# A change to a kernel

A Trainium2 kernel in raw Bass. Each change is traced through the code before it is run; then its result is given, and at the end why.

## The inputs

From the reference program:

~~~python
D_MODEL = 2048
BATCH = 1
SEQ = 256
DEPTH = 1
DEC_BATCH = 8
DEC_SEQ = 8
PAST_LEN = 2048
PAGE_SIZE = 128
N_BRANCH = 4
MIX_W = D_MODEL // 4
CONV_W = 4
LRU_W = MIX_W
LRU_BLOCKS = 8
LRU_BD = LRU_W // LRU_BLOCKS
LRU_C = 8.0
GM_W = MIX_W
GM_CHUNK = 128
GM_GROUPS = 4
GM_GD = GM_W // GM_GROUPS
RW_W = MIX_W
RW_HD = 64
RW_H = RW_W // RW_HD
RW_DECAY_R = 32
RW_A_R = 32
RW_G_R = 96
RW_P = 3 * RW_W + RW_DECAY_R + RW_A_R + RW_G_R
RW_LN_EPS = 64e-5
ML_W = MIX_W
ML_H = 4
ML_HD = ML_W // ML_H
ML_CHUNK = 64
D_FF = ((8 * D_MODEL + 3 * 256 - 1) // (3 * 256)) * 256
PROJ_SIZES = (LRU_W, LRU_W, GM_W, GM_W, RW_P, ML_W, ML_W, ML_W, ML_H, ML_H, N_BRANCH * D_MODEL)
P_TOTAL = sum(PROJ_SIZES)
N_STATE = 8
kernel_name = 'gated_parallel_recurrent_hybrid_step'
F32 = jnp.float32
~~~

The reference program's inputs, by name, type and shape:

~~~text
x_prompt: float32 [1, 256, 2048]
x_sample: float32 [8, 8, 2048]
state_lru_conv: float32 [1, 8, 3, 512]
state_lru_h: float32 [1, 8, 512]
state_rwkv_shift: float32 [1, 8, 1696]
state_rwkv_wkv: float32 [1, 8, 8, 64, 64]
state_mlstm_conv: float32 [1, 8, 3, 512]
state_mlstm_C: float32 [1, 8, 4, 128, 128]
state_mlstm_n: float32 [1, 8, 4, 128]
state_mlstm_m: float32 [1, 8, 4]
norm_pre_mix: float32 [1, 2048]
norm_post_mix: float32 [1, 2048]
norm_pre_ffn: float32 [1, 2048]
norm_post_ffn: float32 [1, 2048]
w_in: float32 [1, 2048, 13480]
lru_conv_w: float32 [1, 4, 512]
lru_conv_b: float32 [1, 512]
lru_wa: float32 [1, 8, 64, 64]
lru_ba: float32 [1, 512]
lru_wx: float32 [1, 8, 64, 64]
lru_bx: float32 [1, 512]
lru_lambda: float32 [1, 512]
gmlp_ln_g: float32 [1, 512]
gmlp_ln_b: float32 [1, 512]
gmlp_ws: float32 [1, 4, 128, 128]
gmlp_bs: float32 [1, 4, 128]
rwkv_mu: float32 [1, 1696]
rwkv_w0: float32 [1, 512]
rwkv_w2: float32 [1, 32, 512]
rwkv_a0: float32 [1, 512]
rwkv_a2: float32 [1, 32, 512]
rwkv_g2: float32 [1, 96, 512]
rwkv_kk: float32 [1, 512]
rwkv_ka: float32 [1, 512]
rwkv_rk: float32 [1, 8, 64]
rwkv_ln_g: float32 [1, 512]
rwkv_ln_b: float32 [1, 512]
mlstm_conv_w: float32 [1, 4, 512]
mlstm_conv_b: float32 [1, 512]
mlstm_wq: float32 [1, 4, 128, 128]
mlstm_wk: float32 [1, 4, 128, 128]
mlstm_bi: float32 [1, 4]
mlstm_bf: float32 [1, 4]
mlstm_norm_g: float32 [1, 512]
mlstm_skip: float32 [1, 512]
w_branch: float32 [1, 4, 512, 2048]
w_out: float32 [1, 2048, 2048]
w_ff_in: float32 [1, 2048, 11264]
w_ff_out: float32 [1, 5632, 2048]
~~~

## The kernel

This version passes the check below. Parts that the changes do not touch are left out, as marked.

~~~python
from contextlib import ExitStack
import numpy as np
import concourse.bass as bass
from concourse import mybir
F32 = mybir.dt.float32
F32R = mybir.dt.float32r
ALU = mybir.AluOpType
ACT = mybir.ActivationFunctionType
AX = mybir.AxisListType
P = 128
D = 2048
KD = D // P
TP = 256
NS, LS = 8, 8
T = TP + NS * LS
# ... lines 16 to 24 left out
PIECE = 8
RING = 4
AHEAD = 3
AFTER = 5
# ... lines 29 to 33 left out
ZB = {"lx": 0, "lg": 4, "gv": 8, "gu": 12, "low": 16, "mx": 17, "mv": 21, "mo": 25, "r": 29, "k": 33, "v": 37,
      "gd": 41}
# ... lines 36 to 40 left out
FF0 = OUT0 + 2 * KD
FFIN = 4 * HALF
FFOUT = 3 * KD
NPIECES = FF0 + 2 * (FFIN + FFOUT)
OUT_TILES = [8, 8, HALF - 16]
def layout(widths):
    at, n = {}, 0
    for name, w in widths:
        at[name] = (n, w)
# ... lines 50 to 63 left out
OUTS, NOUT = layout([("lconv", C4 * NSEQ * 3), ("lh", C4 * NSEQ), ("mconv", C4 * NSEQ * 3), ("n", 4 * NSEQ),
                     ("m", NSEQ), ("shift", 12 * NSEQ), ("shift_gd", NSEQ), ("shift_low", NSEQ)])
def build(nc, a):
    sems = {}
    ctx = ExitStack()
    with ctx:
        def S(name):
            if name not in sems:
                sems[name] = ctx.enter_context(nc.semaphore(name))
            return sems[name]
# ... lines 74 to 76 left out
        w_hi = sb("w_hi", [P, RING, PIECE * P], F32R)
# ... lines 78 to 92 left out
        small = sb("small", [P, NOUT])
# ... lines 94 to 96 left out
        ARENA = 17720
        arena = sb("arena", [P, ARENA], c=p1)
# ... lines 99 to 105 left out
        banks_g = ctx.enter_context(nc.psum_tensor("banks_g", [P, 4 * 512], F32))
        banks_m = ctx.enter_context(nc.psum_tensor("banks_m", [P, 4 * 512], F32))
        G = [banks_g[:, 512 * i:512 * i + 512] for i in range(4)]
        M = [banks_m[:, 512 * i:512 * i + 512] for i in range(4)]
        class Views:
            def __init__(self, at=0, limit=ARENA):
                self.at, self.limit = at, limit
            def take(self, *shape, parts=P):
                n = int(np.prod(shape))
                v = arena[0:parts, self.at:self.at + n]
                self.at += n
                assert self.at <= self.limit, (self.at, self.limit)
                if len(shape) == 2:
                    v = v.rearrange("p (a b) -> p a b", a=shape[0])
                if len(shape) == 3:
                    v = v.rearrange("p (a b c) -> p a b c", a=shape[0], b=shape[1])
                return v
# ... lines 123 to 144 left out
        b_tok = arena[:, 2 * C4 * PAD3 + C4 * T:2 * C4 * PAD3 + C4 * T + 3 * MIX].rearrange("p (a b) -> p a b", a=3)
# ... lines 146 to 180 left out
        d_rep = [arena[32 * i:32 * i + 4, d_row_at + (4 + i) * T:d_row_at + (5 + i) * T] for i in (1, 2)]
        d_sel = [arena[32 * i:32 * i + 4, d_rc_at:d_rc_at + 4 * P] for i in range(3)]
# ... lines 183 to 188 left out
        d_qs = vd.take(64)
        vc = Views()
        vh = Views(limit=13 * 256)
        (h_N, h_Q, h_F, h_ak, h_rb, h_rk, h_T, h_P2, h_Q2, h_E, h_btok, h_ktok, h_vtok) = [
# ... lines 193 to 199 stand in the diff
        c_gd = vc.take(T, parts=96)
        c_low = vc.take(T, parts=64)
        c_g2 = vc.take(MIX, parts=96)
        c_lora = vc.take(MIX, parts=64)
        c_wend = vc.take(4, 4 + NS)
        c_S = vc.take(4, 64)
        c_Ss = vc.take(4, NS, HD)
        assert vc.at >= vd.at
        c_sh = vc.take(12, NS)
        c_shlow = vc.take(NS, parts=64)
        c_shgd = vc.take(NS, parts=96)
        c_r, c_k, c_v = [vc.take(4, T) for _ in range(3)]
# ... lines 212 to 215 left out
        assert merging.at <= vc.at
        def O(name, parts=P):
            at, n = OUTS[name]
            return small[0:parts, at:at + n]
        zD = a["front_scratch"]
# ... lines 221 to 229 left out
        def planned(b, *key):
            plan[key] = (b, uses[b])
# ... lines 232 to 242 left out
        for h in range(4):
            for b, name in ((0, "D_q"), (1, "D_k"), (2, "D_ktok"), (3, "D_vtok"), (0, "D_Mb"), (1, "D_eb"), (2, "D_sb"),
# ... lines 245 to 248 left out
            planned(2, "D_Cp", h)
# ... lines 250 to 252 left out
        for h in range(4):
            for key in (("C_kk_sum", h), ("C_rk_sum", h)):
                planned(h, *key)
# ... lines 256 to 265 left out
                for h in range(4):
                    planned(2 * ((h + 1) % 2), "C_Ss", h)
        for h in range(4):
            for name in ("C_mean", "C_var", "C_gate"):
# ... lines 270 to 277 stand in the diff
            part[eng](at[name] - back)
        def stored(sp, block):
            part[sp](2 * block + 5 + AFTER)
            for b in range(4):
                n = len(range(b, block + 1, 4))
                if n:
                    sp.wait_ge(S(f"ev_out{b}"), 16 * (n + 1))
        def read(*key):
            return S(f"bank_read{plan[key][0]}")
        def use(*key):
            b, i = plan[key]
            return f"bank_read{b}", i + 1
        def was_read(eng, *key):
            if eng in part:
                part[eng](at[key])
            b, i = plan[key]
            eng.wait_ge(S(f"bank_read{b}"), i + 1)
        def mixers_pe(pe, pieces):
            def fill(name, n):
                at[name] = pieces(n)
            ident, ones = K("ident"), K("ones")
            def bank(*key):
                at[key] = pieces(0)
                b, i = plan[key]
# ... lines 302 to 304 left out
            def filled(mm, *key):
                mm.then_inc(S(f"bank_full{plan[key][0]}"), 1)
            def single(lhs, rhs, *key, parts=P):
                o = bank(*key)
                filled(pe.matmul(o[0:parts, 0:T], lhs, rhs, start=True, stop=True), *key)
            fill("A_conv", 9)
            pe.wait_ge(S("A_weights_in"), 32)
            pe.wait_ge(S("A_conv"), 2 * C4)
            pe.wait_ge(S("norm_std"), NORM["x"])
            for c in range(C4):
                single(a_wa[:, c, :], a_xc[:, c, :], "A_r", c)
            fill("A_r_read", 1)
# ... lines 317 to 329 stand in the diff
                for c in range(C4):
                    mm = pe.transpose(o[0:n, c * P:(c + 1) * P], b_v[:, c, t0:t0 + n], ident)
                filled(mm, "B_turned", t)
            fill("B_tok", 1)
# ... lines 334 to 336 left out
            for c in range(C4):
                f = slice(c * P, (c + 1) * P)
                o = bank("B_s", c)
                pe.matmul(o[:, 0:P], b_tok[:, 0, f], b_ws[:, c, :], start=True, stop=True, skip_group_check=True)
# ... lines 341 to 347 stand in the diff
            for t, (t0, n) in enumerate(token_tiles):
                pe.transpose(o[0:n, 4 * t:4 * t + 4], d_rows[:, 1, t0:t0 + n], K("ident", 4)[:, 0:4])
            filled(pe.matmul(o[:, 16:16 + 4 * NSEQ], K("ones", 4), d_md.rearrange("p a b -> p (a b)"),
                             start=True, stop=True), "D_turned")
            fill("D_conv", 14)
            pe.wait_ge(S("D_silu"), 1)
            for h in range(4):
                fill(("D_wq", h), 3)
# ... lines 356 to 371 left out
                outs = [bank("D_Mb", h), bank("D_eb", h), bank("D_sb", h)]
                filled(pe.matmul(outs[0][:, 0:T], sel[0], d_rows[:, 0, :], start=True, stop=True), "D_Mb", h)
                filled(pe.matmul(outs[1][:, 0:T], sel[1], d_rep[0], start=True, stop=True), "D_eb", h)
                filled(pe.matmul(outs[2][:, 0:64], sel[2], d_rep[1][:, TP:T], start=True, stop=True), "D_sb", h)
                fill(("D_qk_", h), 1)
# ... lines 377 to 383 left out
                fill(("D_num_", h), 2)
                was_read(pe, "D_qk", h)
                was_read(pe, "D_vtok", h)
                was_read(pe, "D_sb", h)
# ... lines 388 to 398 left out
                fill(("D_mean_", h), 1)
                was_read(pe, "D_num", h)
                single(ones, d_h, "D_mean", h)
                fill(("D_sq", h), 1)
                pe.wait_ge(S("D_sq"), h + 1)
                single(ones, d_s, "D_var", h)
                fill(("D_vm", h), 1)
# ... lines 406 to 412 left out
                o = bank("D_Cp", h)
                for t in range(2):
                    pe.matmul(o[:, 0:P + 1], e_ktok[:, t, :], d_vp[:, t, 0:P + 1], start=t == 0, stop=t == 1,
                              skip_group_check=True)
                filled(pe.matmul(o[:, P + 2:P + 2 + NS], e_ktok[0:64, 2, :], d_wm[:, :, h], start=True, stop=True,
                                 skip_group_check=True), "D_Cp", h)
# ... lines 419 to 426 stand in the diff
                outs = [bank("C_lora", what, h) for what in range(2)]
                for what in range(2):
                    r = slice(32 * what, 32 * what + 32)
                    filled(pe.matmul(outs[what][:, 0:T], c_lora[r, h * P:(h + 1) * P], c_low[r, :], start=True,
                                     stop=True), "C_lora", what, h)
            fill("C_kk", 5)
# ... lines 433 to 439 stand in the diff
            fill("C_scaled", 14)
            pe.wait_ge(S("C_scaled"), 1)
            for ch in range(5):
# ... lines 443 to 478 left out
                fill(("C_QI", n), 2)
# ... lines 480 to 483 left out
                fill(("C_2", n), 1)
# ... lines 485 to 489 left out
                fill(("C_4", n), 1)
# ... lines 491 to 493 left out
                if not smp:
                    closed(heads(pair, 1, (of(h_Q2), of(h_P2), 1, 1)), "C_t4")
                    fill(("C_8", n), 1)
                    was_read(pe, "C_t4", n)
                    closed(heads(opened("C_t8"), 0, (of(h_P2), of(h_T), 1, 1)), "C_t8")
                    fill(("C_8t", n), 1)
# ... lines 500 to 503 left out
                    fill(("C_Z", n), 1)
# ... lines 505 to 507 left out
                    fill(("C_Z2", n), 1)
# ... lines 509 to 513 left out
                    fill(("C_R", n), 1)
                    was_read(pe, "C_rhs", n)
                    closed(heads(opened("C_y"), 0, (of(h_T), of(h_P2), 1, 0)), "C_y")
                    fill(("C_Y", n), 1)
# ... lines 518 to 521 left out
                    fill(("C_U", n), 1)
# ... lines 523 to 526 left out
                else:
# ... lines 528 to 539 left out
                    fill(("C_U0", n), 1)
# ... lines 541 to 543 left out
                    fill(("C_R", n), 1)
# ... lines 545 to 555 left out
                    fill(("C_Y", n), 1)
                    was_read(pe, "C_y", n)
                    closed(heads(pair, 0, (of(h_vtok), of(h_rk), 1, 0), (of(h_F), of(h_rb), 1, 0), first=False), "C_o")
                    for h in hs:
                        fill(("C_um", h), 1)
# ... lines 561 to 571 left out
            fill("C_mean", 1)
# ... lines 573 to 575 left out
            fill("C_var", 1)
# ... lines 577 to 579 left out
            for h in hs:
                single(c_g2[:, h * P:(h + 1) * P], c_gd, "C_gate", h)
        def padded(sp, dst, samples, name, sem):
            stored(sp, ZB[name] + 3)
            sp.dma_start(dst[:, :, 3:3 + TP], whole(name)[:, :, 0:TP]).then_inc(sem, 16)
            sp.dma_start(samples, whole(name)[:, :, TP:T]).then_inc(sem, 16)
        def whole(name):
            return zD[ZB[name]:ZB[name] + 4].rearrange("c p t -> p c t")
        def mixers_sp(sp):
            def after(*key):
                part[sp](at[key if len(key) > 1 else key[0]] + AFTER)
# ... lines 591 to 597 left out
            stored(sp, ZB["lg"] + 3)
            sp.dma_start(a_gz, whole("lg")).then_inc(S("A_gz_in"), 16)
            stored(sp, ZB["gv"] + 3)
            sp.dma_start(b_v, whole("gv")).then_inc(S("B_v_in"), 16)
            stored(sp, ZB["gu"] + 3)
# ... lines 603 to 606 left out
            after("A_tail")
            sp.wait_ge(S("y_lo_made"), C4)
            low = zD[ZB["low"]]
            stored(sp, ZB["low"])
            sp.dma_start(d_rows[:, 0, :], low[64:68, :]).then_inc(S("D_rows_in"), 16)
            sp.dma_start(d_rows[:, 1, :], low[96:100, :]).then_inc(S("D_rows_in"), 16)
# ... lines 613 to 629 left out
            stored(sp, ZB["mo"] + 3)
# ... lines 631 to 633 left out
            for h in range(4):
                if h in features:
                    name, dst = features[h]
                    stored(sp, ZB[name] + 3)
                    sp.dma_start(dst, whole(name)).then_inc(S(f"C_{name}_in"), 16)
                if h < 3:
                    after("D_ktok", h)
                    for name in ("D_q", "D_k", "D_ktok"):
# ... lines 642 to 648 stand in the diff
                sp.wait_ge(S("D_Cp"), h + 1)
                sp.dma_start(a["mCp"][:, h], e_vtok[:, 0, 0:P]).then_inc(S("D_out"), 16)
                if h < 3:
                    sp.wait_ge(S("D_out"), 32 * (h + 1))
                    sp.dma_start(d_C, a["ml_C"][:, h + 1]).then_inc(S("D_C_in"), 16)
# ... lines 654 to 666 stand in the diff
            for c in range(C4):
                full(act, "A_r", c)
                sc.activation(a_r[:, c, :], M[c][:, 0:T], ACT.Sigmoid, bias=V("ba", c)).then_inc(read("A_r", c), 1)
            for c in range(C4):
                full(act, "A_i", c)
                sc.activation(a_i[:, c, :], M[c][:, 0:T], ACT.Sigmoid, bias=V("bx", c)).then_inc(read("A_i", c), 1)
            act.wait_ge(S("A_soft"), 1)
# ... lines 674 to 681 stand in the diff
            upto(act, "A_tail", 1)
            act.wait_ge(S("A_gz_in"), 16)
            sc.activation(a_gz, a_gz, ACT.Gelu_apprx_tanh).then_inc(S("A_gelu"), 1)
# ... lines 685 to 690 stand in the diff
            upto(act, "B_in")
            full(act, "B_var")
            sc.activation(b_std, M[1][:, 0:T], ACT.Sqrt, scale=1.0 / MIX, bias=V("eps5")).then_inc(read("B_var"), 1)
            for t, (n, bank) in enumerate(((P, 2), (P, 3), (64, 0))):
# ... lines 695 to 703 left out
            upto(act, "D_rows", 8)
            act.wait_ge(S("D_abs"), 1)
            sc.activation(d_rows[:, 4, :], d_rows[:, 3, :], ACT.Exp, scale=-1.0).then_inc(S("D_exp"), 1)
            upto(act, "D_rows", 1)
# ... lines 708 to 717 left out
            upto(act, "D_conv", 2)
            upto(act, "D_conv")
            act.wait_ge(S("D_conv"), 2 * C4)
            sc.activation(d_c, d_c, ACT.Silu).then_inc(S("D_silu"), 1)
            for h in range(4):
# ... lines 723 to 726 left out
                full(act, "D_eb", h)
                sc.activation(e_em, M[1][:, 0:T], ACT.Copy).then_inc(read("D_eb", h), 1)
# ... lines 729 to 732 left out
                was_read(act, "D_Mb", h)
                sc.activation(e_E[:, 0:384], e_E[:, 0:384], ACT.Exp, scale=-1.0).then_inc(S("D_Eexp"), 1)
                sc.activation(e_E[0:64, 384:448], e_E[0:64, 384:448], ACT.Exp, scale=-1.0).then_inc(S("D_Eexp"), 1)
                full(act, "D_var", h)
                sc.activation(d_s, M[3][:, 0:T], ACT.Sqrt, scale=1.0 / P, bias=V("eps6")).then_inc(read("D_var", h), 1)
                act.wait_ge(S("D_y"), h + 1)
# ... lines 739 to 745 stand in the diff
            upto(act, "C_low")
            for h in range(4):
                for what, dst, bias in ((0, c_w, "w0"), (1, c_a, "a0")):
                    full(act, "C_lora", what, h)
# ... lines 750 to 754 left out
            upto(act, "C_rk", 2)
# ... lines 756 to 762 left out
            upto(act, "end")
# ... lines 764 to 770 left out
        def mixers_dve(dve, link, sync):
# ... lines 772 to 824 left out
            upto(dve, "A_conv", 5)
# ... lines 826 to 829 left out
            upto(dve, "A_conv")
# ... lines 831 to 833 left out
            upto(dve, "A_tail", 4)
# ... lines 835 to 840 left out
            upto(dve, "A_tail", 2)
# ... lines 842 to 853 left out
            upto(dve, "A_tail")
# ... lines 855 to 858 left out
            upto(dve, "B_in")
# ... lines 860 to 866 left out
            tt(b_ws, b_ws, bc(K("maskD")[:, 0:P], 1, C4), ALU.mult).then_inc(S("B_masked"), 1)
            tt(b_wss, b_wss, bc(K("maskS", 64), 1, C4), ALU.mult).then_inc(S("B_masked"), 1)
            was_read(dve, "B_var")
            link(v.reciprocal(b_std, b_std)); sync()
            link(tt(b_v, b_v, bc(b_std, 1, C4), ALU.mult)); sync()
            for c in range(C4):
                ts(b_v[:, c, :], b_v[:, c, :], V("ln_g", c), V("ln_b", c), ALU.mult, ALU.add).then_inc(S("B_v"), 1)
            dve.wait_ge(S("B_gelu_u"), 1)
            for c in range(C4):
                full(dve, "B_s", c)
                tt(b_q[:, c, :], M[c][:, 0:T], b_bias[:, c, :], ALU.add).then_inc(read("B_s", c), 1)
            for c in range(C4):
                was_read(dve, "B_s", c)
                tt(b_q[:, c, :], b_q[:, c, :], b_u[:, c, :], ALU.mult).then_inc(S("B_y"), 1)
# ... lines 881 to 893 left out
            upto(dve, "D_rows", 8)
            dve.wait_ge(S("D_exp"), 1)
            softplus_of(rf, r4, r2, r3, r5, r6, 1)
            upto(dve, "D_rows", 4)
# ... lines 898 to 911 left out
            put(tt(d_md, bc(d_mend, 2, 4), bc(K("ident", 4)[:, 0:4], 1, NSEQ), ALU.mult), "D_rows", 1)
# ... lines 913 to 923 left out
            upto(dve, "D_conv", 10)
# ... lines 925 to 929 left out
            upto(dve, "D_conv")
# ... lines 931 to 936 left out
            for h in range(4):
                tok = lambda bank: M[bank][:, 0:TP].rearrange("p (t e) -> p t e", t=2)
                if h:
                    dve.wait_ge(S("D_out"), 32 * h)
# ... lines 941 to 946 left out
                full(dve, "D_Mb", h)
# ... lines 948 to 950 left out
                ts(e_E[0:64, 384:448], M[0][0:64, TP:T], g3[0:64, 2, h:h + 1], 0.0, ALU.subtract, ALU.max).then_inc(read("D_Mb", h), 1)
                full(dve, "D_sb", h)
                was_read(dve, "D_q", h)
                put(tt(d_qs, e_q[:, TP:T], M[2][:, 0:64], ALU.mult), *use("D_sb", h))
# ... lines 955 to 962 left out
                was_read(dve, "D_Mb", h)
# ... lines 964 to 970 left out
                was_read(dve, "D_eb", h)
# ... lines 972 to 995 left out
                full(dve, "D_Cp", h)
                v.tensor_copy(e_vtok[:, 0, 0:P], M[2][:, 0:P]).then_inc(S("D_Cp"), 1)
# ... lines 998 to 1000 left out
                tt(on[:, h, 1:], d_n[:, h, :], M[2][:, P + 2:P + 2 + NS], ALU.add).then_inc(read("D_Cp", h), 1)
# ... lines 1002 to 1004 left out
            def mix_in(z, d, mu, state, shift_out, name):
                link(v.tensor_copy(shift_out[:, :, 0:1], z[:, :, TP - 1:TP]))
                link(v.tensor_copy(shift_out[:, :, 1:], seq_ends(z)))
                link(tt(d[:, :, 1:T], z[:, :, 0:T - 1], z[:, :, 1:T], ALU.subtract))
                link(ts(d[:, :, 0:1], z[:, :, 0:1], -1.0, None, ALU.mult)); sync()
                link(tt(seq_starts(d), state, seq_starts(z), ALU.subtract)); sync()
# ... lines 1011 to 1017 stand in the diff
                upto(dve, "C_low", back)
                dve.wait_ge(S(f"C_{name}_in"), 16)
                mix_in(z.unsqueeze(1), d.unsqueeze(1), V(mu, parts=parts), state.unsqueeze(1),
                       O(f"shift_{name}", parts).unsqueeze(1), f"C_mixed_{name}")
            sh = O("shift").rearrange("p (c s) -> p c s", c=12)
            for x, z, name, back in ((1, c_k, "k", 4), (0, c_r, "r", 2), (2, c_v, "v", 0)):
                upto(dve, "C_low", back)
                dve.wait_ge(S(f"C_{name}_in"), 16)
                mix_in(z, c_d, V(f"mu_{name}", 0, 4), c_sh[:, 4 * x:4 * x + 4, :], sh[:, 4 * x:4 * x + 4, :],
                       f"C_mixed_{name}")
# ... lines 1028 to 1033 stand in the diff
                                     ALU.add).then_inc(S("C_scan"), 1)
            for h in range(4):
                was_read(dve, "C_lora", 1, h)
                was_read(dve, "C_kk_sum", h)
# ... lines 1038 to 1042 left out
            upto(dve, "C_rk", 3)
            link(tt(c_rk, c_r, c_k, ALU.mult)); sync()
            put(tt(c_rk, c_rk, vb4("rk"), ALU.mult), "C_rk", 1)
            upto(dve, "C_scaled", 6)
# ... lines 1047 to 1050 left out
            upto(dve, "C_scaled", 4)
# ... lines 1052 to 1058 left out
            upto(dve, "C_scaled", 1)
# ... lines 1060 to 1069 left out
            for ch in range(5):
                n = ch
                smp = ch == 4
                def made(key, slot, slots=1):
                    both_banks = banks_m[:, 512 * plan[key][0]:512 * plan[key][0] + 1024].rearrange("p (r c) -> p r c", r=2)
# ... lines 1075 to 1079 left out
                def masked(dst, key, slot, mask):
                    return tt(split(dst), made(key, slot, dst.shape[1] // 4), like(dst, mask), ALU.mult)
                def copied(dst, key, slot):
                    return v.tensor_copy(split(dst), made(key, slot, dst.shape[1] // 4))
                def added(dst, key, slot):
                    return tt(split(dst), split(dst), made(key, slot), ALU.add)
# ... lines 1086 to 1165 left out
            upto(dve, "end", 6)
# ... lines 1167 to 1169 left out
            upto(dve, "end", 3)
            link(tt(c_t, c_t, vb4("rln_b"), ALU.add)); sync()
            link(tt(c_t, c_t, c_rk, ALU.add)); sync()
            upto(dve, "end")
# ... lines 1174 to 1189 left out
        LEAD = 16
# ... lines 1191 to 1205 left out
        def branches_out(eng, n):
            for b in range(4):
                if n % 2:
                    eng.wait_ge(S(f"evac_m{b}"), n // 2 + 2)
                else:
                    eng.wait_ge(S(f"evac{b}"), use_pass[b] + n // 2 + 2)
# ... lines 1212 to 1216 left out
        def phases():
# ... lines 1218 to 1220 left out
            for h in range(2):
                yield f"in{h}", FF0 + h * (FFIN + FFOUT), HALF // 2, [8] * 8
                yield f"ff{h}", FF0 + h * (FFIN + FFOUT) + FFIN, 4, OUT_TILES * 4
        tiles_of = {}
        for _, base, turns, pat in phases():
# ... lines 1226 to 1229 left out
        def _(pool):
            nc.gpsimd.nop().then_inc(S("w_lo_made"), RING)
            for name, base, turns, pat in phases():
                with pool.Fori(0, turns) as i:
                    for q, tiles in enumerate(pat):
                        n = tiles * P
                        pool.wait_ge(S("w_hi_made"), i * len(pat) + (base + q + 1))
                        for c0, c1 in ((0, n // 2), (n // 2, n)):
                            low = nc.gpsimd.tensor_tensor(w_lo[:, q % RING, c0:c1], w_raw[:, q % RING, c0:c1],
                                                          w_hi[:, q % RING, c0:c1].bitcast(F32), ALU.subtract)
                        low.then_inc(S("w_lo_made"), 1)
# ... lines 1241 to 1249 left out
        def _(pe):
# ... lines 1251 to 1254 left out
            def products(p, q, b, tiles, hi, lo, k0, first, last, halves_made=None, banks=G):
                pe.wait_ge(S("w_lo_made"), p + (RING + 1))
                for k in range(tiles):
                    if halves_made:
                        pe.wait_ge(S(halves_made), k0 + k + 1)
                    wh = w_hi[:, q % RING, k * P:(k + 1) * P]
# ... lines 1261 to 1296 left out
                with pe.Fori(0, turns) as i:
                    for j in range(4):
                        block, b = p0 // 2 + j, (p0 // 2 + j) % 4
                        front_block(i + block // 4, b, i * 8 + (p0 + 2 * j))
# ... lines 1301 to 1308 stand in the diff
                first_product(w_hi[:, 0], x_hi, tile, start=tile[0] == 0)
            pe.wait_ge(S("x_lo_made"), 2)
            for tile in first_tiles(0):
                first_product(w_hi[:, 0], x_lo, tile)
            pe.wait_ge(S("w_lo_made"), RING + 1)
# ... lines 1314 to 1316 left out
            for p in range(1, 8):
                pe.wait_ge(S("w_lo_made"), p + (RING + 1))
                for tile in first_tiles(p):
                    pe.wait_ge(S("x_lo_made"), tile[0] + 1)
                    first_product(w_hi[:, p % RING], x_hi, tile)
                    first_product(w_hi[:, p % RING], x_lo, tile)
# ... lines 1323 to 1326 left out
            for block in range(4, LEAD // 2):
# ... lines 1328 to 1334 left out
            front_done = [LEAD]
            def pieces(n):
                for p in range(front_done[0], min(front_done[0] + n, NFRONT)):
                    front_block(p // 8, p // 2 % 4, p - p % 2, (p % 2,))
                    front_done[0] = p + 1
                return front_done[0]
# ... lines 1341 to 1345 left out
            with pe.Fori(0, KD // 2) as i:
                for j in range(2):
                    for half in range(2):
                        q = 2 * j + half
                        pe.wait_ge(S("w_lo_made"), i * 4 + (PASS0 + q + RING + 1))
                        for b in (2 * half, 2 * half + 1):
# ... lines 1352 to 1355 left out
                            for k in range(4):
                                c = (4 * (b % 2) + k) * P
                                wh, wl = w_hi[:, q, c:c + P], w_lo[:, q, c:c + P]
                                out, y = (G if j == 0 else M)[b][:, 0:T], 4 * b + k
# ... lines 1360 to 1371 left out
            sum_by_token("mix_sq", "mix_added")
            spread("mix", M[0:1])
            for h in range(2):
                base = FF0 + h * (FFIN + FFOUT)
# ... lines 1376 to 1381 stand in the diff
                        for k in sorted({tile[0] for tile in tiles}):
                            row = [(G[b][:, 0:T], slice(t * P, t * P + P)) for kt, b, t in tiles if kt == k]
                            pe.wait_ge(S("x2_hi_made"), k + 1)
                            for out, cols in row:
                                pe.matmul(out, w_hi[:, p % RING, cols], x_hi[:, k, :], start=k == 0, stop=False)
                                pe.matmul(out, w_lo[:, p % RING, cols], x_hi[:, k, :], start=False, stop=False)
                            pe.wait_ge(S("x2_lo_made"), k + 1)
                            for out, cols in row:
                                mm = pe.matmul(out, w_hi[:, p % RING, cols], x_lo[:, k, :], start=False, stop=k == KD - 1)
                        mm.then_inc(S("w_used"), 1)
                    pe.wait_ge(S("x2_kept"), KD)
                    for b in (1, 2):
                        for half in range(2):
                            p = FF0 + 6 + 2 * b + half
                            products(p, p % RING, b, 8, x_hi, x_lo, 8 * half, half == 0, half == 1, banks=M)
                            if p == FF0 + 8:
                                sum_squares("x2")
                    for b in (2, 3):
                        p = FF0 + 8 + 2 * b
# ... lines 1401 to 1414 left out
            spread("ff", (M[0], G[3]))
        @block.sync
        def _(sp):
            def load(p, q, src):
                sp.wait_ge(S("w_lo_made"), p + 1)
# ... lines 1420 to 1423 left out
            def first_load(p):
                src, n = first_source(p)
                sp.wait_ge(S("w_lo_made"), p + 1)
# ... lines 1427 to 1434 left out
            front_done = [8]
            def front_sp(level):
                for p in range(front_done[0], min(level, NFRONT)):
                    load(p, p % RING, a["w_f"][p // 2, :, (p % 2) * 1024:(p % 2) * 1024 + 1024])
                front_done[0] = max(front_done[0], min(level, NFRONT))
            part[sp] = front_sp
            front_sp(LEAD - 4)
# ... lines 1442 to 1447 left out
            def gates(n):
                if n >= 4:
                    branches_out(sp, n - 4)
                sp.dma_start(g_in[:, n % 4, :, :], zD[NZ + 4 * n:NZ + 4 * n + 4].rearrange("b p t -> p b t")
# ... lines 1452 to 1473 left out
            for p in range(8):
                src, n = first_ff(p)
                sp.wait_ge(S("w_lo_made"), FF0 + p + 1)
                sp.dma_start(w_raw[:, p % RING, :].rearrange("p (b n) -> p b n", b=n), src
                             ).then_inc(S(f"w_raw_in{p % RING}"), 16)
            for h in range(2):
                with sp.Fori(1 - h, TURNS) as i:
                    for q in range(8):
                        load(i * 8 + (FF0 + h * (FFIN + FFOUT) + q), q,
                             one(a["w_fi"][bass.ds(i * 4 + (h * HALF * 2 + q // 2), 1), :, (q % 2) * 1024:(q % 2) * 1024 + 1024]))
                with sp.Fori(0, 4) as i:
                    for q in range(12):
                        c0 = sum(OUT_TILES[:q % 3]) * P
                        load(i * 12 + (FF0 + h * (FFIN + FFOUT) + FFIN + q), q,
# ... lines 1488 to 1493 left out
        def _(act):
            def run(base, turns, pat, tasks, done=0):
                n = len(pat)
                def turn(i, last):
                    for q in range(n):
                        ahead = q + AHEAD
                        if last:
                            p = base + (turns - 1) * n + ahead
                            if p < NPIECES:
                                split_at(p, ahead, tiles_of[p], None, None)
                        else:
                            split_at(base + ahead, ahead, pat[ahead % n], i, n)
                        if q in tasks:
                            tasks[q](i)
                def split_at(p0, q, tiles, i, n):
# ... lines 1509 to 1512 left out
                    nc.scalar.activation(w_hi[:, slot, 0:tiles * P], w_raw[:, slot, 0:tiles * P],
# ... lines 1514 to 1530 left out
            act.wait_ge(S("dve_order"), 1)
            nc.scalar.activation(ev[:, 0, 0:1], small[:, 0:1], ACT.Copy)
            act.wait_ge(S("vec_in"), 16)
            def first_split(p):
                act.wait_ge(S(f"w_raw_in{p % RING}"), 16 * (p // RING + 1))
                act.wait_ge(S("w_used"), p + 1)
                nc.scalar.activation(w_hi[:, p % RING, :], w_raw[:, p % RING, :], ACT.Copy).then_inc(S("w_hi_made"), 1)
# ... lines 1538 to 1566 left out
            def front_out(use, b, row, gates):
# ... lines 1568 to 1571 left out
                act.dma_start(zD[row].rearrange("a p n -> (a p) n"), ev[:, b, :]).then_inc(S(f"ev_out{b}"), 16)
# ... lines 1573 to 1582 left out
            def store_blocks(upto):
                for block in range(stored_blocks[0], upto):
                    front_out(block // 4, block % 4, slice(block, block + 1), block >= NZ)
                stored_blocks[0] = max(stored_blocks[0], upto)
            for p in range(8, LEAD):
                first_split(p + AHEAD)
                if p == 8:
                    store_blocks(2)
# ... lines 1591 to 1607 stand in the diff
                front_turns(at["end"], (NFRONT - at["end"]) // 8, True)
            def high_merged(n):
                act.wait_ge(S("g_sum"), n + 1)
                nc.scalar.activation(x_hi[:, n, :], g_t[:, n % 2, 0, :], ACT.Copy).then_inc(S("m_hi_made"), 1)
            for p in range(PASS0, OUT0):
# ... lines 1613 to 1615 left out
                nc.scalar.activation(w_hi[:, q % RING, :], w_raw[:, q % RING, :], ACT.Copy).then_inc(S("w_hi_made"), 1)
# ... lines 1617 to 1619 left out
            def out_square(b):
                def task(i):
# ... lines 1622 to 1625 left out
                    nc.scalar.activation(term[:, b % 2, :], G[b][:, 0:T], ACT.Square).then_inc(S("mix_sq"), 1)
                return task
            run(OUT0, KD // 4, [8] * 8, {4 + b: out_square(b) for b in range(4)})
            def ff_split(n):
                p = FF0 + n
                act.wait_ge(S(f"w_raw_in{p % RING}"), 16 * (p // RING + 1))
                act.wait_ge(S("w_used"), p + 1)
                nc.scalar.activation(w_hi[:, p % RING, :], w_raw[:, p % RING, :], ACT.Copy).then_inc(S("w_hi_made"), 1)
# ... lines 1634 to 1645 left out
            for h in range(2):
# ... lines 1647 to 1657 left out
                base = FF0 + h * (FFIN + FFOUT)
# ... lines 1659 to 1685 left out
            for p in range(NPIECES - FFOUT + AHEAD, NPIECES):
# ... lines 1687 to 1689 left out
                nc.scalar.activation(w_hi[:, p % RING, 0:n], w_raw[:, p % RING, 0:n], ACT.Copy).then_inc(S("w_hi_made"), 1)
# ... lines 1691 to 1698 left out
            nc.scalar.activation(rstd[:, :], G[3][:, 0:T], ACT.Copy).then_inc(S("rstd_kept"), 1)
# ... lines 1700 to 1703 left out
            act.dma_start(a["small"], small[:, :]).then_inc(S("small_out"), 16)
# ... lines 1705 to 1707 left out
        def _(dve):
            count = [0]
            def link(ins):
                count[0] += 1
                ins.then_inc(S("dve_order"), 1)
            def sync():
                dve.wait_ge(S("dve_order"), count[0])
# ... lines 1715 to 1724 left out
            link(v.memset(small[:, :], 0.0))
# ... lines 1726 to 1745 left out
            def front_evac(use, b, p, bank=None):
                multiplied(p)
                dve.wait_ge(S(f"ev_out{b}"), use * 16 + 16)
                v.tensor_tensor(ev[:, b, :], (G[b] if bank is None else bank)[:, 0:T], rstd[:, :],
# ... lines 1750 to 1755 left out
            for block in range(LEAD // 2):
                front_evac(block // 4, block % 4, 2 * block + 1 if block >= 4 else 6 + block // 2,
                           M[SPARE[block]] if block in SPARE else None)
            front_done = [LEAD]
            def front_dve(level):
                for p in range(front_done[0], level):
                    if p % 2:
                        front_evac(p // 8, p // 2 % 4, p)
                front_done[0] = max(front_done[0], level)
            part[dve] = front_dve
# ... lines 1766 to 1773 left out
            for n in range(KD):
                gt = g_t[:, n % 2]
                dve.wait_ge(S(f"g_in{n % 4}"), 16 * (n // 4) + 16)
                for b in range(4):
                    if b % 2 == 0:
                        multiplied(PASS0 + 2 * n + b // 2)
                    v.tensor_tensor(gt[:, b, :], (M if n % 2 else G)[b][:, 0:T], g_in[:, n % 4, b, :],
# ... lines 1781 to 1794 left out
            with dve.Fori(0, KD // 4) as i:
                for b in range(4):
# ... lines 1797 to 1799 left out
                    v.tensor_copy(row, G[b][:, 0:T].unsqueeze(1)).then_inc(S(f"evac{b}"), 1)
# ... lines 1801 to 1811 left out
            def low(k):
# ... lines 1813 to 1817 left out
            for k in range(KD):
                dve.wait_ge(S("rows_scaled"), k + 1)
                v.tensor_tensor(slots[k], slots[k], xres[:, k, :], ALU.add).then_inc(S("x2_made"), 1)
                if k:
                    low(k - 1)
                if k + 2 < KD:
                    scaled(k + 2)
            low(KD - 1)
# ... lines 1826 to 1848 left out
            pair_evac(0, G[0], G[1], FF0 + 6, FF0 + 6, "evac0", "evac1")
            pair_evac(1, G[2], G[3], FF0 + 7, FF0 + 7, "evac2", "evac3")
            pair_gated(0, "evac1", use_ff[0][1] + 2)
            pair_gated(1, "evac3", use_ff[0][3] + 2)
            pair_evac(2, M[1], M[2], FF0 + 9, FF0 + 11, "evac_m1", "evac_m2")
            pair_gated(2, "evac_m2", KD // 2 + 2)
            pair_evac(3, G[2], G[3], FF0 + 13, FF0 + 15, "evac2", "evac3")
            pair_gated(3, "evac3", use_ff[0][3] + 3)
            v.memset(ssum2[:, :], 0.0).then_inc(S("ff_added"), 1)
            for h in range(2):
                base = FF0 + h * (FFIN + FFOUT)
                with dve.Fori(2 - 2 * h, TURNS) as i:
                    for j in range(2):
# ... lines 1862 to 1864 left out
                        v.tensor_tensor(gate[:, j, :], G[2 * j][:, 0:T], rstd[:, :], ALU.mult).then_inc(S(f"evac{2 * j}"), 1)
                        multiplied(i * 8 + (base + 4 * j + 3))
                        v.tensor_tensor(term[:, j, :], G[2 * j + 1][:, 0:T], rstd[:, :], ALU.mult).then_inc(S(f"evac{2 * j + 1}"), 1)
# ... lines 1868 to 1877 left out
                with dve.Fori(0, 4) as i:
                    for b in range(4):
# ... lines 1880 to 1883 left out
                        if h == 0:
                            v.tensor_copy(row, G[b][:, 0:T].unsqueeze(1)).then_inc(S(f"evac{b}"), 1)
                        else:
                            v.tensor_tensor(row, row, G[b][:, 0:T].unsqueeze(1), ALU.add).then_inc(S(f"evac{b}"), 1)
# ... lines 1888 to 1908 left out
def kernel(**inp):
# ... lines 1910 to 1919 left out
    def rows(x, at=0):
# ... lines 1921 to 1956 left out
    for n, (at, w) in CON.items():
# ... lines 1958 to 1971 left out
    sizes = [("lx", MIX), ("lg", MIX), ("gu", MIX), ("gv", MIX), ("r", MIX), ("k", MIX), ("v", MIX), ("wd", 32),
             ("ad", 32), ("gd", 96), ("mx", MIX), ("mv", MIX), ("mo", MIX), ("mi", 4), ("mf", 4), ("gate", 4 * D)]
    col, at = {}, 0
# ... lines 1975 to 1978 left out
    for n, b in ZB.items():
        if n in col:
            wz[:, b * P:b * P + col[n].shape[1]] = col[n]
    low = ZB["low"] * P
    for n, o in (("wd", 0), ("ad", 32), ("mi", 64), ("mf", 96)):
        wz[:, low + o:low + o + col[n].shape[1]] = col[n]
# ... lines 1985 to 2023 left out
    outs = {"y": (P, KD, T), "small": (P, NOUT), "gv": (P, C4, NS * LS), "mCp": (P, 4, P), "mCs": (P, 4, NS, P),
# ... lines 2025 to 2031 left out
    ap["front_scratch"] = nc.dram_tensor("front_scratch", (NF, P, T), F32).ap()
# ... lines 2033 to 2036 left out
    def sm(name, *shape, parts=P):
        at, w = OUTS[name]
        return o["small"][:parts, at:at + w].reshape((parts,) + shape)
# ... lines 2040 to 2059 left out
~~~

## The check

Each version is built for the chip and then run in the instruction-level simulator with its race detector on. The run must end, and the outputs must be finite and agree with the reference within bounds. A version can fail by a data race, a semaphore race, a deadlock, NaN or inf, wrong values, a read of memory that it has not written, or a refusal by the build. The simulator fills memory that was never written with NaN and refuses most reads of bytes that still belong to an earlier tile.

## Change 1, to the kernel above

~~~diff
--- before.py
+++ after.py
@@ -193,7 +193,7 @@
             vh.take(4, 64) for _ in range(13)]
         h_masked = arena[:, 4 * 256:6 * 256].rearrange("p (h e) -> p h e", e=64)
         h_turned = arena[:, 10 * 256:13 * 256].rearrange("p (h e) -> p h e", e=64)
-        c_d = vc.take(4, T)
+        c_d = arena[:, 1414:1414 + 4 * T].rearrange("p (a b) -> p a b", a=4)
         c_d96 = arena[0:96, 0:T]
         vc.at = vh.limit
         c_w, c_a, c_kk, c_t, c_rk = [vc.take(4, T) for _ in range(5)]
@@ -270,8 +270,11 @@
                 planned(h, name, h)
         at = {}
         part = {}
+        ahead = {}
         def full(eng, *key):
             part[eng](at[key])
+            if eng in ahead:
+                ahead[eng](at[key] + 1)
             b, i = plan[key]
             eng.wait_ge(S(f"bank_full{b}"), i + 1)
         def upto(eng, name, back=0):
@@ -317,13 +320,13 @@
             for c in range(C4):
                 single(a_wx[:, c, :], a_xc[:, c, :], "A_i", c)
             fill("A_tail", 5)
-            fill("B_in", 3)
+            fill("B_in", 6)
             pe.wait_ge(S("B_added"), 1)
             single(ones, b_q[:, 0, :], "B_sum")
             fill("B_sq", 2)
             pe.wait_ge(S("B_added"), 2)
             single(ones, b_q[:, 0, :], "B_var")
-            fill("B_v", 2)
+            fill("B_v", 3)
             pe.wait_ge(S("B_v"), C4)
             for t, (t0, n) in enumerate(((0, P), (P, P), (TP, 64))):
                 o = bank("B_turned", t)
@@ -341,7 +344,7 @@
                 pe.matmul(o[:, P:TP], b_tok[:, 1, f], b_ws[:, c, :], start=True, stop=True, skip_group_check=True)
                 filled(pe.matmul(o[:, TP:T], b_tok[0:64, 2, f], b_wss[:, c, :], start=True, stop=True,
                                  skip_group_check=True), "B_s", c)
-            fill("D_rows", 9)
+            fill("D_rows", 10)
             pe.wait_ge(S("D_rows"), 1)
             token_tiles = ((0, P), (P, P), (TP, 64))
             o = bank("D_turned")
@@ -419,8 +422,9 @@
             hs = range(4)
             both = (slice(0, 64), slice(64, P))
             ident2 = K("ident2")
-            fill("C_low", 8)
+            fill("C_low", 9)
             pe.wait_ge(S("C_low"), 2)
+            pe.wait_ge(S("C_lora_in"), 32)
             for h in hs:
                 if h == 2:
                     fill("C_decays", 3)
@@ -433,7 +437,7 @@
             pe.wait_ge(S("C_kk_sq"), 1)
             for h in hs:
                 single(K("ones2"), c_rk[:, h, :], "C_kk_sum", h)
-            fill("C_rk", 5)
+            fill("C_rk", 6)
             pe.wait_ge(S("C_rk"), 1)
             for h in hs:
                 single(K("ones2"), c_rk[:, h, :], "C_rk_sum", h)
@@ -642,7 +646,16 @@
                         was_read(sp, name, h)
                     sp.dma_start(d_wq, a["ml_wq"][h + 1]).then_inc(S("D_wq_in"), 16)
                     sp.dma_start(d_wk, a["ml_wk"][h + 1]).then_inc(S("D_wq_in"), 16)
+                if h == 3:
+                    part[sp](at[("D_sb", h)] + AFTER)
+                    for name in ("D_Mb", "D_eb", "D_sb"):
+                        was_read(sp, name, h)
+                    sp.dma_start(c_low, zD[ZB["low"]][0:64, :]).then_inc(S("C_low_in"), 16)
+                    stored(sp, ZB["gd"])
+                    sp.dma_start(c_gd, zD[ZB["gd"]][0:96, :]).then_inc(S("C_gd_in"), 16)
                 after("D_Cp", h)
+                if h == 3:
+                    part[sp](at[("D_Cp", h)] + AFTER + 3)
                 was_read(sp, "D_Cs", h, 0)
                 was_read(sp, "D_Cs", h, 1)
                 sp.dma_start(a["mCs"][:, h], d_C).then_inc(S("D_out"), 16)
@@ -654,13 +667,10 @@
             sp.wait_ge(S("y_lo_made"), 3 * C4)
             was_read(sp, "D_Cp", 3)
             sp.wait_ge(S("D_out"), 128)
-            sp.dma_start(c_low, zD[ZB["low"]][0:64, :]).then_inc(S("C_low_in"), 16)
-            stored(sp, ZB["gd"])
-            sp.dma_start(c_gd, zD[ZB["gd"]][0:96, :]).then_inc(S("C_gd_in"), 16)
             sp.dma_start(c_lora, a["rw_lora"]).then_inc(S("C_lora_in"), 16)
             sp.dma_start(c_g2, a["rw_g2"]).then_inc(S("C_lora_in"), 16)
             sp.dma_start(c_Ss, a["rw_S"]).then_inc(S("C_Ss_in"), 16)
-        def mixers_act(act):
+        def mixers_act(act, front_split):
             sc = nc.scalar
             act.wait_ge(S("A_abs"), 1)
             sc.activation(a_t[:, 1, :], a_t[:, 0, :], ACT.Exp, scale=-1.0).then_inc(S("A_exp"), 1)
@@ -674,8 +684,10 @@
             for c in range(C4):
                 was_read(act, "A_r", c)
                 sc.activation(a_a[:, c, :], a_r[:, c, :], ACT.Exp, scale=a_t[:, 5, c:c + 1]).then_inc(S("A_a"), 1)
+            front_split(at["A_tail"] - 4)
             for c in range(C4):
                 sc.activation(a_r[:, c, :], a_r[:, c, :], ACT.Tanh, scale=a_t[:, 4, c:c + 1]).then_inc(S("A_p"), 1)
+            front_split(at["A_tail"] - 3)
             act.wait_ge(S("A_p"), C4)
             act.wait_ge(S("A_conv"), 2 * C4)
             sc.activation(a_acc[:, :, 0:T], a_r, ACT.Sqrt).then_inc(S("A_root"), 1)
@@ -685,6 +697,7 @@
             act.wait_ge(S("B_v_in"), 16)
             sc.activation(b_v, b_v, ACT.Gelu_apprx_tanh).then_inc(S("B_gelu"), 1)
             upto(act, "A_tail")
+            front_split(at["A_tail"] + 2)
             act.wait_ge(S("A_y"), 1)
             for c in range(C4):
                 sc.activation(y_hi[:, c, :], a_i[:, c, :], ACT.Copy).then_inc(S("y_hi_made"), 1)
@@ -739,7 +752,6 @@
                 sc.activation(y_hi[:, 12 + h, :], d_h, ACT.Copy).then_inc(S("y_hi_made"), 1)
             upto(act, "C_low", 6)
             act.wait_ge(S("C_mixed_low"), 1)
-            act.wait_ge(S("C_lora_in"), 32)
             sc.activation(c_low[0:32, :], c_low[0:32, :], ACT.Tanh).then_inc(S("C_low"), 1)
             act.wait_ge(S("C_mixed_gd"), 1)
             sc.activation(c_gd, c_gd, ACT.Sigmoid).then_inc(S("C_low"), 1)
@@ -1011,7 +1023,6 @@
                 link(tt(d, d, bc(mu, 2, T), ALU.mult)); sync()
                 put(tt(z, z, d, ALU.add), name, 1)
             vb4 = lambda name: bc(V(name, 0, 4), 2, T)
-            dve.wait_ge(S("D_out"), 128)
             dve.wait_ge(S("C_sh_in"), 48)
             for z, d, mu, state, name, parts, back in ((c_low, c_d96[0:64], "mu_low", c_shlow, "low", 64, 7),
                                                        (c_gd, c_d96, "mu_gd", c_shgd, "gd", 96, 6)):
@@ -1028,6 +1039,7 @@
                 if x == 1:
                     link(tt(c_kk, c_k, vb4("kk"), ALU.mult)); sync()
                     put(tt(c_rk, c_kk, c_kk, ALU.mult), "C_kk_sq", 1)
+            dve.wait_ge(S("D_out"), 128)
             for h in range(4):
                 was_read(dve, "C_lora", 0, h)
                 v.tensor_tensor_scan(c_t[:, h, :], gate[:, 0, :], c_w[:, h, :], 0.0, ALU.mult,
@@ -1301,8 +1313,13 @@
             def first_product(w, x, tile, start=False, stop=False):
                 k, b, t = tile
                 return pe.matmul(G[b][:, 0:T], w[:, t * P:t * P + P], x[:, k, :], start=start, stop=stop)
+            def idle_products(lhs, rhs, out, n):
+                for _ in range(n):
+                    pe.matmul(out[:, 0:T], lhs, rhs, start=True, stop=True)
             for b in range(4):
                 pe.wait_ge(S(f"evac{b}"), 1)
+            pe.wait_ge(S("dve_order"), 1)
+            idle_products(small[:, 0:P], small[:, 0:T], M[3], 9)
             pe.wait_ge(S("w_hi_made"), 1)
             pe.wait_ge(S("x_hi_made"), 2)
             for tile in first_tiles(0):
@@ -1376,6 +1393,8 @@
                 if h == 0:
                     for b in range(4):
                         pe.wait_ge(S(f"evac{b}"), use_ff[0][b] + 1)
+                    pe.wait_ge(S("w_lo_made"), FF0 + (RING + 1))
+                    idle_products(w_hi[:, 0, 0:P], w_hi[:, 0, 0:T], G[3], 14)
                     for p in range(8):
                         pe.wait_ge(S("w_lo_made"), FF0 + p + (RING + 1))
                         tiles = first_tiles(p)
@@ -1591,17 +1610,23 @@
                 elif p > 8 and p % 2:
                     store_blocks(p // 2)
             front_done = [LEAD]
-            def front_act(level):
-                for p in range(front_done[0], level):
+            split_done = [LEAD]
+            def front_split(level):
+                for p in range(split_done[0], level):
                     q = p + AHEAD
                     act.wait_ge(S(f"w_raw_in{q % RING}"), 16 * (q // RING + 1))
                     act.wait_ge(S("w_used"), q + 1)
                     nc.scalar.activation(w_hi[:, q % RING, :], w_raw[:, q % RING, :], ACT.Copy).then_inc(S("w_hi_made"), 1)
+                split_done[0] = max(split_done[0], level)
+            def front_act(level):
+                for p in range(front_done[0], level):
+                    front_split(min(p + 2, level))
                     if p % 2:
                         store_blocks(p // 2)
                 front_done[0] = max(front_done[0], level)
             part[act] = front_act
-            mixers_act(act)
+            ahead[act] = front_split
+            mixers_act(act, front_split)
             front_act(at["end"])
             store_blocks(at["end"] // 2)
             if at["end"] < NFRONT:
~~~

### Trace

1. The hunks in order.
- `c_d` moves to arena floats 1414..2693. `c_d96` stays at 0..319.
- `full` gains `ahead[eng](at[key] + 1)`, used for ACT only.
- `fill` counts rise: B_in 3→6, B_v 2→3, D_rows 9→10, C_low 8→9, C_rk 5→6.
- PE takes over the wait `C_lora_in` 32 from ACT.
- SP loads `c_low` and `c_gd` in head 3, after the reads of D_Mb, D_eb and D_sb. The level at D_Cp rises by 3.
- `mixers_act` gets three explicit `front_split` calls.
- DVE waits `D_out` 128 only before the scan, after the `mix_in` calls.
- `idle_products`: 9 into M[3] from `small`, 14 into G[3] from `w_hi` slot 0.
- `front_act` is divided into `front_split` and stores.

2. Arena. `vc.at = vh.limit` resets the cursor to 13*256 = 3328, so dropping the `take` shifts nothing. c_w 3328, c_a 4608, c_kk 5888, c_t 7168, c_rk 8448, c_gd 9728, c_low 10048, c_g2 10368, c_lora 10880, c_wend 11392, c_S 11440, c_Ss 11696, ending at 13744. c_sh and c_r, c_k, c_v follow and end at 17696, under 17720. The assert `vc.at >= vd.at` keeps all D views below 13744, so c_sh, c_r, c_k and c_v cannot alias D views.

3. `ahead`: can ACT wait for a piece that PE cannot finish? `front_split(at+1)` reaches p = at, q = at+3, and waits `w_used >= at+4`. With `w_used` starting RING = 4 ahead, that asks for pieces below at. PE has finished exactly those when it reaches the bank. Raw piece at+3 is needed; an SP `AFTER` of 5 loads through at+4. The margin is one piece, and it closes.

4. Explicit splits, with numbers. LEAD 16, so A_conv = 25, A_r_read = 26, A_tail = 31, B_in = 37. `front_split(27)` has q up to 29 and needs piece 25 used: that is the A_r_read fill. `front_split(28)` has q = 30 and needs piece 26, which follows the A_i products; those need only the A_r reads that ACT has already issued. Raw 30: `stored(sp, ZB["gv"] + 3)` first loads below 2*11+10 = 32 and only then waits for stores.

5. `front_split(33)` after `upto(act, "A_tail")`: q = 35, so piece 31 must be used. PE goes from `fill("A_tail", 5)` into `fill("B_in", 6)` with no mixer wait between. Piece 31 is split already. Raw 35: `stored(sp, ZB["gu"] + 3)` loads below 40 before its wait on block 15. That wait follows `b_v`, whose block 11 is stored by `upto(act, "A_tail", 1)` (level 30, blocks 0..13). Does DVE starve for stores meanwhile? At level 31 it evacuates block 14, which needs block 10 stored; level 25 stored it. No cycle.

6. Can a split be done twice? `split_done` keeps the maximum, and `front_act` uses `min(p + 2, level)`. The danger is an `ahead` call that passes at["end"], whose pieces another loop splits. The last ACT bank keys are C_gate or earlier, and `upto(dve, "end", 6)` suggests that end lies several pieces later. The visible fills put C_gate near 197. The line that sets "end" is left out, so this closes on printed evidence only in part.

7. SP hoist, deadlock side. In head 3 SP loads to at[D_sb]+5, then waits for three bank reads. PE needs no more weights to issue these products; ACT's `full(act, "D_eb", 3)` needs at+3. Then `stored(sp, ZB["gd"])`: block 41 needs ACT level 86, and visible fills put D_sb of head 3 near 97 or later. The D_eb read just awaited is behind that level, so the stores were issued. This closes.

8. `AFTER + 3` at D_Cp: loading piece D_Cp+7 needs piece D_Cp+3 lowered, hence split level D_Cp+1. After its head-3 work ACT goes to `upto(act, "C_low", 6)`, level about D_Cp+3, and PE is in `fill("C_low", 9)` with no wait. SP gets through, stores mCs and mCp, waits `D_out` 128, loads lora. PE's last piece of that fill may wait for SP to resume loading, and SP depends on head-3 results only. DVE no longer needs `D_out` for `mix_in`; its C_low_in and C_gd_in loads are already issued. No cycle.

9. SP hoist, memory side: what lived at 9728..10367? The new wait names exactly the head-3 products that read `sel`, `d_rows` and `d_rep`, including PE's operand reads, since a bank is read only after its matmul fills it. The vd lines are left out, so a different D view there cannot be excluded. Only the targeted wait is visible.

10. DVE writes these `c_` views before `D_out` 128: c_d96, c_d, c_low, c_gd, c_k, c_kk, c_rk, c_r, c_v. The in-flight DMAs read `d_C` (8*128 = 1024 floats) and `e_vtok[:, 0, 0:P]`. Does one overlap? An `e_vtok` of 3*130 = 390 behind `e_q` and `e_k` (320 each) and `e_ktok` (3*128 = 384) would end at exactly 1414, the new `c_d` start, and 0..319 would then be `e_q`. PE has finished with that when DVE passes `full(dve, "D_Cp", h)`. This is an inference; addresses are left out. The scan into c_t is after the wait. c_w and c_a are written by ACT after C_lora, which follows PE's `C_lora_in` 32, issued behind SP's `D_out` 128. c_lora and c_g2 are covered by the same PE wait.

11. `c_d` against the h views: it crosses h blocks 5 to 10. The printed users of `c_d` are `mix_in` calls on DVE, before the chunk loop writes h views. `c_d96` no longer shares bytes with `c_d`.

12. First idle products. NOUT = 108+36+108+36+9+108+9+9 = 423, so `small[:, 0:T]` (320) is in bounds. `dve_order >= 1` is the same condition behind which ACT reads `small`, and `link(v.memset(small...))` writes it. F32 operands and 320 fp32 columns fit one bank. M[3] is then only overwritten by PE later; the Trainium skill states that matmuls complete in program order, so later PE increments also cover the reads of `small`.

13. Second idle products. `w_lo_made >= FF0 + RING + 1` means piece FF0 has been split and lowered, so `w_hi` slot 0 is written; it is replaced only after `w_used` advances behind PE's real use. G[3] is covered by `evac3 >= use_ff[0][3] + 1`. ACT's Square also reads G[3], but `sum_by_token("mix_sq", "mix_added")` stands before it on PE. The later first tiles begin with `start=k == 0`, so the idle values are cleared. The skill's rule that `first_mm` overwrites supports this.

14. Weighing. No counted wait fails, and no printed operand is illegal. The riskiest access is the early write of `c_low`/`c_gd` and of `c_d` while head 3 still finishes. It is closed as far as visible by `was_read(sp, name, h)` and the shift to 1414; a race there is the leading alternative, with a deadlock at the one-piece margins next. The forecast is a pass.

Verdict before the run: it passes the check (chance of passing: 74 in 100).

### Result

The version deadlocked.

~~~text
DeadlockException: Deadlock detected!
simulate(): machine quiescent with 7 timeline(s) still parked — deadlock:
  Core 0: DVE waits for ACT, ACT waits for DVE.
  The program has branches, so an instruction said to be still to come may never run.
  Core 0: DVE is stuck at I-13223 (EventSemaphore, just before kernel.py:1774): B_gelu_u (Sem217) is 0 and must be >= 1. ACT I-11100 (Activation, kernel.py:711) would add 1, but comes 7 instructions after I-11089, where ACT is stuck.
  Core 0: ACT is stuck at I-11089 (DMACopy, kernel.py:1591): evac3 (Sem113) is 5 and must be >= 6. DVE I-13224 (TensorTensor, kernel.py:1774) would add 1, but comes 1 instruction after I-13223, where DVE is stuck; 36 more instructions would add to it.
  Core 0: SP is stuck at I-9765 (DMACopy, kernel.py:1439): w_lo_made (Sem100) is 49 and must be >= 50. PL I-64 (TensorTensor, kernel.py:1250) adds 1 on each pass of its loop, and PL is stuck in that loop at I-68; 55 more instructions would add to it.
  Core 0: PE is stuck at I-1622 (EventSemaphore, just before kernel.py:343): bank_read2 (Sem130) is 2 and must be >= 3. ACT I-11094 (Activation, kernel.py:709) would add 1, but comes 3 instructions after I-11089, where ACT is stuck; 54 more instructions would add to it.
  Core 0: PL is stuck at I-68 (TensorTensor, kernel.py:1250): w_hi_made (Sem101) is 45 and must be >= 46. ACT I-11092 (Activation, kernel.py:1619) would add 1, but comes 2 instructions after I-11089, where ACT is stuck; 334 more instructions would add to it.
~~~

## Trying a fix

ACT waits for `evac3` 6, the evacuation of block 19 (piece 39); DVE would make it, but first waits for `B_gelu_u`, which ACT issues later. The changed fills give B_in 37, B_sq 39, B_v 42. At `B_turned`, `front_act(42)` reaches p = 41 and calls `store_blocks(20)`. DVE's last level is `was_read(dve, "B_var")`, 39, which evacuates only through piece 37, block 18. `fill("B_v", 3)` set this off: with 2 the level is 41 and ACT stores only through block 18. A repair must bring ACT's level back within DVE's reach. Restoring 2 also makes D_rows 52, not 53; at 53, `upto(act, "D_rows", 1)` needs piece 49 while `upto(dve, "D_rows", 4)` ends at 47, likely the same slip.

~~~diff
--- before.py
+++ after.py
@@ -327,5 +327,5 @@
             pe.wait_ge(S("B_added"), 2)
             single(ones, b_q[:, 0, :], "B_var")
-            fill("B_v", 3)
+            fill("B_v", 2)
             pe.wait_ge(S("B_v"), C4)
             for t, (t0, n) in enumerate(((0, P), (P, P), (TP, 64))):
~~~

At level 41 ACT needs piece 37, which DVE evacuated at level 39, so the cycle opens. D_rows becomes 52, an even shift of 4 from the passing kernel, so ACT and DVE levels in the D part keep their old parities. Every other line of the change stays. From C_low the shift is odd, 5; the printed levels there still close. The hoisted loads and early DVE writes over left-out views remain the main risk. Chance of passing: 70 in 100.

The patched version passed the check.

The run confirms that 41 opens the cycle; the patched version was not run on a chip. The patch cures the fault and gives up the piece added at `fill("B_v", 3)`. That a repair "must bring ACT's level back" is too strict: by the count, evacuating block 19 on DVE before its `B_gelu_u` wait would open this cycle too. "likely the same slip" at D_rows 53 guesses at left-out lines: it needs DVE to wait for ACT there, and no run stopped there. "From C_low the shift is odd, 5" holds until `fill("C_rk", 6)`, which makes it 6.

## Why change 1 failed

The rule comes from the code: blocks that ACT stores before it signals must be ones that DVE evacuates before it waits. The old levels, B_in 34, B_sq 36 and B_v 38, kept it: DVE evacuated through block 17, and ACT stored through 17.

A chip would likely hang too (not run): the Trainium skill on hangs lists unsatisfiable semaphore waits as a usual cause, and both queues are in order.

The trace in hindsight. Steps 4 and 5 counted levels only as far as `B_in` = 37. No step checked the waits at B_sq and B_v, although step 1 listed "B_v 2→3" and steps 6 and 7 summed fills past them. Step 14's "No counted wait fails" therefore covers only the waits that were counted, and the forecast of a pass drawn from it is false.

Printed code showed DVE's side: `was_read(dve, "B_var")` is its last level before `dve.wait_ge(S("B_gelu_u"), 1)`. The body of ACT's loop over the three `B_turned` banks is left out, and the message is what places the `B_gelu_u` signal behind the store. The raise at B_in without the one at B_v closes, as the patched version shows. By the count the raise at B_v alone closes at this place too (34, 36, 39; not run).

Step 14's alternative, a race on the early `c_low`/`c_gd`/`c_d` writes, concerns lines that stand unchanged in the patched version, and no race was reported there.

To carry over. When interleave counts change, recompute for each engine its level at every cross-engine wait, and check that the last block one engine must store before signalling is one the other evacuates before waiting for that signal. Do the odd/even rounding with all changed counts together.
